# A change to a kernel

A Trainium2 kernel in raw Bass. Each change is traced through the code before it is run; then its result is given, and at the end why.

## The inputs

From the reference program:

~~~python
D_MODEL = 1024
BATCH = 1
SEQ = 256
DEPTH = 2
N_MEM = 256
HEAD_DIM = 64
MIX_WIDTH = D_MODEL
MEM_HEADS = 4
MEM_WIDTH = MEM_HEADS * HEAD_DIM
MAIN_WIDTH = MIX_WIDTH - MEM_WIDTH
SB_HEADS = MAIN_WIDTH // HEAD_DIM
CONV_WIDTH = 3
D_FF = -(-8 * D_MODEL // (3 * 256)) * 256
N_A_LAYERS = DEPTH // 2
N_B_LAYERS = DEPTH - N_A_LAYERS
BLOCK_Q = 128
EPS = 1e-6
DEPTH_2 = 1
GRID_W = 64
CTX_LEN = 256
N_MOD = 6
SGU_WIDTH = 1024
SGU_CHUNK = 128
SGU_GROUPS = 8
SGU_GROUP_DIM = SGU_WIDTH // SGU_GROUPS
GLA_HEADS = 4
GLA_KEY_DIM = D_MODEL // 2
GLA_VAL_DIM = D_MODEL
GLA_HEAD_K = GLA_KEY_DIM // GLA_HEADS
GLA_HEAD_V = GLA_VAL_DIM // GLA_HEADS
GLA_RANK = 16
GLA_GATE_NORMALIZER = 16.0
GLA_CHUNK = 64
D_FF_2 = 2816
CONV_K = 3
IN_SPLITS = (SGU_WIDTH, SGU_WIDTH, GLA_KEY_DIM, GLA_VAL_DIM, D_MODEL, D_MODEL, GLA_KEY_DIM, GLA_VAL_DIM, 2 * GLA_RANK)
D_IN = sum(IN_SPLITS)
OFF_KVG = sum(IN_SPLITS[:6])
_drawn_inputs = setup_inputs
def setup_inputs(seed=0):
    out = dict(first_inputs(seed))
    for name, value in second_inputs(seed + 1).items():
        if name != "x":
            out[name + "_2"] = value
    return out
def setup_inputs(seed=0):
    import zlib
    import numpy as np
    out = dict(_drawn_inputs(seed))
    spreads = {}
    factors = {'kv_norm': 17.176,
     'ffn_norm': 3.302,
     'mem_norm': 8.0,
     'final_norm': 2.761,
     'ctx_2': 3.027,
     'c_ctx_2': 4.365,
     'b_ada_2': 5.273,
     'sgu_ln_g_2': 26.73,
     'sgu_ln_b_2': 200.0,
     'sgu_b_2': 13.506,
     'gla_w2_2': 3.039,
     'gla_b2_2': 8.0,
     'gla_norm_g_2': 15.176,
     'ffn_conv_b_2': 64.0,
     'norm2_g_2': 5.302}
    for name, (base, spread) in spreads.items():
        noise = np.random.default_rng([zlib.crc32(name.encode()), seed]).standard_normal(out[name].shape)
        drawn = base * np.exp(spread * noise) if base else spread * noise
        out[name] = __import__('jax').numpy.asarray(drawn.astype(out[name].dtype))
    for name, factor in factors.items():
        out[name] = (out[name] * factor).astype(out[name].dtype)
    return out
~~~

## The kernel

This version passes the check below. Parts that the changes do not touch are left out, as marked.

~~~python
from contextlib import ExitStack, contextmanager
import numpy as np
import concourse.bass as bass
from concourse import mybir
P = 128
D = 1024
KC = D // P
T = 256
TT = T // P
FF = 2816
FC = FF // P
HD = 64
MAIN = 768
MC = MAIN // P
SBH = MAIN // HD
MEMH = 4
NMOD = 48
GH = 4
GCH = 64
GN = T // GCH
ROWS, COLS = 4, 64
RANK = 16
EPS = 1e-6
RING = 4
# ... lines 25 to 27 left out
ACT = mybir.ActivationFunctionType
ALU = mybir.AluOpType
AX = mybir.AxisListType.X
EN = mybir.EngineType
ENGINES = [EN.PE, EN.Activation, EN.DVE, EN.Pool, EN.SP]
FFN_SLOTS = 3 * FC
N_SLOTS = (2 * (2 + 2) + 20 + KC + FFN_SLOTS + 12 + KC + KC + FFN_SLOTS + NMOD + 13
           + 8 + 8 + 1 + 4 + 4 + 8 + 8 + 8 + 8 + 3 * KC + FFN_SLOTS)
VEC_PARTS = [("mem_norm", 8), ("mix0", 8), ("mix1", 8), ("kv", 8), ("ffn0", 8), ("ffn1", 8), ("final", 8),
             ("norm1", 8), ("norm2", 8), ("final2", 8), ("conv", 3 * MC), ("b_ada", NMOD),
             ("gla_b2", 2 * GH), ("gla_g", 8), ("fconv", 9 * FC), ("fconv_b", FC), ("c", 16)]
VEC_AT, VEC_N = {}, 0
for _name, _n in VEC_PARTS:
    VEC_AT[_name] = VEC_N
    VEC_N += _n
class Mark:
    def __init__(self, counter, n, loop):
        self.counter, self.n, self.loop = counter, n, loop
    def value(self):
        if self.loop is None:
            return self.n
        per = self.loop.per.get(self.counter, 0)
        if self.loop.open:
            return self.n + self.loop.i * per
        return self.n + (self.loop.count - 1) * per
class Counter:
    def __init__(self, sem):
        self.sem, self.n, self.loop = sem, 0, None
    def after(self, instruction):
        instruction.then_inc(self.sem, 1)
        self.n += 1
        return Mark(self, self.n, self.loop)
    def last(self):
        return Mark(self, self.n, self.loop)
class Loop:
    def __init__(self, i, count, per):
        self.i, self.count, self.per, self.open = i, count, per, True
def wait(engine, *marks):
    for m in marks:
        if m is not None:
            engine.wait_ge(m.counter.sem, m.value())
def build(nc, stream, vec, xT, memT, ctxT, sq_consts, masks, scan_mask, sgu_bc, sgu_wT, gla_w2, out):
    pe, act, dve, pool, sp = nc.tensor, nc.scalar, nc.vector, nc.gpsimd, nc.sync
    with ExitStack() as ctx:
        def sb(name, shape, dt=F32):
            return ctx.enter_context(nc.sbuf_tensor(name, shape, dt))
        def sem(name):
            return ctx.enter_context(nc.semaphore(name))
# ... lines 76 to 78 left out
        X = sb("X", [P, KC, T])
        H = (sb("H_hi", [P, KC, T], F32R), sb("H_lo", [P, KC, T], F32R))
        Y = (sb("Y_hi", [P, KC, T], F32R), sb("Y_lo", [P, KC, T], F32R))
        SQ = sb("SQ", [P, KC, T])
        RS = sb("RS", [P, 2, T])
        G = (sb("G_hi", [P, T], F32R), sb("G_lo", [P, T], F32R))
        GF = sb("GF", [P, 2, T])
# ... lines 86 to 88 left out
        V = sb("V", [P, VEC_N])
        MOD = sb("MOD", [P, NMOD, 2])
        GS = sb("GS", [P, 3, KC])
        CW = sb("CW", [P, KC, P], F32R)
        ROWS4 = sb("ROWS4", [4, 512])
        EPS_COL = sb("EPS_COL", [P, 1])[:]
        CSF = sb("CSF", [P, KC, 2])
        small = sb("small", [P, 64])
        W2 = sb("W2", [P, 512])
        LR = sb("LR", [P, T])
        ARENA = sb("ARENA", [P, 24832])
        def area(at, *shape):
            n = int(np.prod(shape))
            assert at + n <= 24832
            v = ARENA[:, at:at + n]
            if len(shape) == 1:
                return v
            names = "abc"[:len(shape)]
            return v.rearrange(f"p ({' '.join(names)}) -> p {' '.join(names)}",
                               **{names[i]: shape[i] for i in range(1, len(shape))})
        PS = ctx.enter_context(nc.psum_tensor("PS", [P, 8, 512], F32))
        loaded = [sem(f"loaded{r}") for r in range(RING)]
        s_mem, s_x, s_first, s_second = sem("mem_load"), sem("x_load"), sem("first_loads"), sem("second_loads")
        s_late = sem("late_loads")
        s_out = sem("stored")
        hi, lo, used = Counter(sem("split_hi")), Counter(sem("split_lo")), Counter(sem("slot_used"))
        cP, cA, cD, cG = (Counter(sem(f"{e}_steps")) for e in ("pe", "act", "dve", "pool"))
        counters = [hi, lo, used, cP, cA, cD, cG]
        @contextmanager
        def loop(count, slots, act_steps, dve_steps, pool_steps=0):
# ... lines 119 to 132 left out
        def refill():
            n = hi.n
            if n >= N_SLOTS:
                return
            r, this = n % RING, hi.loop
            step = 0 if this is None else this.i * this.per[hi]
            if n >= RING:
                sp.wait_ge(lo.sem, step + (n - RING + 1))
            sp.dma_start(raw[r][:], stream[n] if this is None else
                         stream[bass.ds(step + n, 1)].rearrange("a p n -> (a p) n")).then_inc(loaded[r], 16)
            act.wait_ge(loaded[r], (0 if this is None else this.i * (16 * this.per[hi] // RING))
                        + 16 * (n // RING + 1))
            if n >= RING:
                act.wait_ge(used.sem, step + (n - RING + 1))
            m = hi.after(act.activation(w_hi[r][:], raw[r][:], ACT.Copy))
            wait(dve, m)
            lo.after(dve.tensor_tensor(w_lo[r][:], raw[r][:], w_hi[r][:], ALU.subtract))
        def slot():
            n = used.n
            pe.wait_ge(lo.sem, n + 1 + (0 if used.loop is None else used.loop.i * used.loop.per[used]))
            return n % RING
        free = {b: [] for b in range(8)}
        def claim(*banks):
            for b in banks:
                wait(pe, *free[b])
                free[b] = []
        def emptied(banks, *marks):
            for b in banks:
                free[b] = list(marks)
        def mm3(o, wh, wl, xh, xl, start, stop):
            pe.matmul(o, wh, xh, start=start, stop=False, skip_group_check=True)
            pe.matmul(o, wh, xl, start=False, stop=False, skip_group_check=True)
            return pe.matmul(o, wl, xh, start=False, stop=stop, skip_group_check=True)
        def mm(o, w, x, start=True, stop=True):
            return pe.matmul(o, w, x, start=start, stop=stop, skip_group_check=True)
        def tall_slot(o, h, ready=()):
            r = slot()
            for k in range(KC):
                if ready:
                    wait(pe, ready[k])
                w = slice(k * P, (k + 1) * P)
                last = mm3(o, w_hi[r][:, w], w_lo[r][:, w], h[0][:, k], h[1][:, k], k == 0, k == KC - 1)
            return used.after(last)
        def wide_slot(outs, h, width, part):
            r = slot()
            per = D // width
            for kk in range(per):
                k = part * per + kk
                w = slice(kk * width, (kk + 1) * width)
                for t, o in enumerate(outs):
                    tk = slice(t * P, (t + 1) * P)
                    mm(o, h[0][:, k, tk], w_hi[r][:, w], k == 0, False)
                    mm(o, h[1][:, k, tk], w_hi[r][:, w], False, False)
                    last = mm(o, h[0][:, k, tk], w_lo[r][:, w], False, k == KC - 1)
            return used.after(last)
        def gain(name, c):
            at = VEC_AT[name] + c
            return V[:, at:at + 1]
        def fence(*engines):
            for e in engines:
                wait(e, cA.last(), cD.last(), cG.last())
        def run(tasks):
            while tasks:
                try:
                    next(tasks[0])
                    return
                except StopIteration:
                    tasks.pop(0)
        def finish(tasks):
            while tasks:
                run(tasks)
        def project(count, h, evac, bg=None, ready=(), bg_steps=1, then=None):
            def one(i, straight):
                b = used.n % RING
                if straight:
                    claim(b)
                m = tall_slot(PS[:, b, 0:T], h, ready if straight and i == 0 else ())
                marks = evac(i, PS[:, b, 0:T], m)
                if straight:
                    emptied([b], *marks)
                if then and i == count - 1:
                    then(i)
                refill()
                if then and i != count - 1:
                    then(i)
            k0 = 0
            if count >= 2 * RING and bg is None and not ready and then is None:
                claim(0, 1, 2, 3)
                k0 = count // RING * RING
                with loop(count // RING, RING, *[RING * s for s in evac.steps]) as i:
                    for k in range(RING):
                        one(i * RING + k, False)
                emptied(range(4), cA.last(), cD.last())
            for k in range(k0, count):
                one(k, True)
                for _ in range(bg_steps):
                    run(bg)
        def project_tokens(width, h, dst, banks, bg=None, bg_steps=1):
            claim(*banks)
            for part in range(KC * width // D):
                m = wide_slot([PS[:, b, 0:width] for b in banks], h, width, part)
                if part == KC * width // D - 1:
                    wait(act, m)
                    m = cA.after(act.activation(dst, PS[:, banks[0]:banks[1] + 1, 0:width], ACT.Copy))
                    emptied(banks, m)
                refill()
                for _ in range(bg_steps):
                    run(bg)
            return m
        def at_chunk(buf, i):
            if type(i) is int:
                return buf[:, i]
            return buf[:, bass.ds(i, 1)].rearrange("p a t -> p (a t)")
        def copy_out(buf, before=None):
            def evac(i, o, m):
                wait(act, m, before)
                return [cA.after(act.activation(at_chunk(buf, i), o, ACT.Copy))]
            evac.steps = (1, 0)
            return evac
        def split(src, dst, ready, shift=None, low=None):
            wait(act, ready)
            if shift is None:
                a = cA.after(act.activation(dst[0], src, ACT.Copy))
                if low is not None:
                    wait(pool, a, ready)
                    return cG.after(pool.tensor_tensor(dst[1], src, dst[0], ALU.subtract))
                wait(dve, a, ready)
                return cD.after(dve.tensor_tensor(dst[1], src, dst[0], ALU.subtract))
            a = cA.after(act.activation(dst[0], src, ACT.Identity, bias=shift))
            wait(dve, a, ready)
            return cD.after(dve.scalar_tensor_tensor(dst[1], src, shift, dst[0], ALU.add, ALU.subtract))
        def power(dst, src, scale, m):
            wait(act, m)
            m = cA.after(act.activation(dst, src, ACT.Ln, bias=EPS_COL, scale=scale))
            wait(act, m)
            return cA.after(act.activation(dst, dst, ACT.Exp, scale=-0.5))
        def squares(src, ready, at=SQ):
            marks = []
            for c in range(0, KC, 2):
                wait(act, *(ready[c:c + 2] if type(ready) is list else [ready]))
                m = cA.after(act.activation(at[:, c:c + 2], src[:, c:c + 2], ACT.Square))
                marks += [m, m]
            return marks
        def sum_squares(marks, b=4, at=SQ):
            claim(b)
            for k in range(KC):
                wait(pe, marks[k])
                last = mm(PS[:, b, 0:T], ONES, at[:, k], k == 0, k == KC - 1)
            return cP.after(last)
        def inverse_rms(m, dst, b=4):
            m = power(dst, PS[:, b, 0:T], 1.0 / D, m)
            emptied([b], m)
            return m
        def apply_norm(src, g, rs, m_rs, dst, shift=None, via=SQ):
            wait(dve, m_rs)
            marks, outs = [], []
            for c in range(KC + 1):
                if c < KC:
                    marks.append(cD.after(dve.scalar_tensor_tensor(via[:, c], src[:, c], g(c), rs,
                                                                   ALU.mult, ALU.mult)))
                if c:
                    k = c - 1
                    outs.append(split(via[:, k], (dst[0][:, k], dst[1][:, k]), marks[k], shift and shift(k),
                                      low="pool" if shift is None and k % 2 else None))
                yield
            return outs
        def whole(task, refills=0):
            left = KC + 1 - refills
            while True:
                left -= 1
                if refills and -refills <= left < 0:
                    refill()
                try:
                    next(task)
                except StopIteration as e:
                    return e.value
        def silu_set():
            act.preload_act_table(ACT.Silu)
        def exp_set():
            act.preload_act_table_set("natural_log_exp_and_others")
        MEM = area(0, KC, T)
        n_second = 0
        sp.dma_start(V[:], vec).then_inc(s_first, 16)
        sp.dma_start(MEM, memT).then_inc(s_mem, 16)
        sp.dma_start(consts[:], sq_consts).then_inc(s_first, 16)
        for dst, src in ((mask_sb[:], masks), (scan_m[:], scan_mask), (W2[0:RANK, :], gla_w2[0]),
                         (W2[32:32 + RANK, :], gla_w2[1])):
            pool.dma_start(dst, src).then_inc(s_second, 16)
            n_second += 16
        IDENT, ONES, TRI, SEL = consts[:, 0], consts[:, 1], consts[:, 2], consts[0:4, 3, 0:2]
# ... lines 323 to 331 left out
        exp_set()
        act.wait_ge(s_mem, 16)
        sq = squares(MEM, None)
        for _ in range(RING):
            refill()
        sp.dma_start(X[:], xT).then_inc(s_x, 16)
        def modulation(g, rows=2, cols=3, held=False):
            claim(rows)
            wait(pe, m_cw)
            for part in range(4):
                r = slot()
                for kk in range(2):
                    k = part * 2 + kk
                    w = slice(kk * 512, (kk + 1) * 512)
                    mm(PS[:, rows, :], CW[:, k], w_hi[r][:, w], k == 0, False)
                    last = mm(PS[:, rows, :], CW[:, k], w_lo[r][:, w], False, k == KC - 1)
                m = used.after(last)
                if not held:
                    refill()
            wait(act, m)
            if mod_read:
                wait(act, mod_read[-1])
            m = cA.after(act.activation(ROWS4[0:4, :], PS[0:4, rows, :], ACT.Copy))
            emptied([rows], m)
            def turn():
                claim(cols)
                wait(pe, m)
                for i in range(4):
                    last = mm(PS[:, cols, 2 * i:2 * i + 2], ROWS4[0:4, i * P:(i + 1) * P], SEL, i == 0, True)
                t = cP.after(last)
                mod_read.append(t)
                wait(dve, t)
                at = VEC_AT["b_ada"] + 4 * g
                d = cD.after(dve.tensor_tensor(
                    MOD[:, 4 * g:4 * g + 4], PS[:, cols, 0:8].rearrange("p (c b) -> p c b", b=2),
                    V[:, at:at + 4].unsqueeze(2).to_broadcast([P, 4, 2]), ALU.add))
                emptied([cols], d)
            return turn
        mod_read = []
        KM = [area(19712 + 512 * l, 2, T) for l in range(2)]
        VM = [area(20736 + 512 * l, TT, 256) for l in range(2)]
        s = sum_squares(sq)
        m_rs = inverse_rms(s, RS[:, 0])
        turn = modulation(0, rows=0, cols=1)
        turn()
        dve.wait_ge(s_mem, 16)
        pool.wait_ge(s_mem, 16)
        mem_ready = apply_norm(MEM, lambda c: gain("mem_norm", c), RS[:, 0], m_rs, Y)
        mem_ready = whole(mem_ready)
        turn = modulation(1, rows=2, cols=3)
        def first_norm():
            nonlocal h_ready
            wait(act, cD.last(), cG.last())
            act.wait_ge(s_x, 16)
            dve.wait_ge(s_x, 16)
            sq = squares(X, None)
            yield
            s = sum_squares(sq, 5)
            yield
            m_rs = inverse_rms(s, RS[:, 1], 5)
            yield
            h_ready = yield from apply_norm(X, lambda c: gain("mix0", c), RS[:, 1], m_rs, H)
        h_ready = None
        bg = [first_norm()]
        for l in range(2):
            project(2, Y, copy_out(KM[l]), bg, mem_ready if l == 0 else (), bg_steps=2)
            if l == 0:
                turn()
            m_vm = project_tokens(256, Y, VM[l], (6, 7), bg, bg_steps=2)
        finish(bg)
        def memory_attention(q, l, EX, PT, ready, bs, os, dst):
            wait(pe, ready)
            claim(*bs)
            for h in range(MEMH):
                c, o = h // 2, HD * (h % 2)
                for t in range(TT):
                    last = mm(PS[:, bs[h], t * T:(t + 1) * T], q[o:o + HD, c, t * P:(t + 1) * P],
                              KM[l][o:o + HD, c, :])
            m = cP.after(last)
            mx, nmx, sm, rc = (small[:, 8 * i:8 * i + 8] for i in range(4))
            yield
            scores = PS[:, bs[0]:bs[3] + 1, :].rearrange("p h (t m) -> p h t m", t=TT)
            wait(dve, m, cD.last())
            m = cD.after(dve.tensor_reduce(mx.rearrange("p (h t) -> p h t", h=4), scores, AX, ALU.max))
            wait(dve, m)
            m = cD.after(dve.tensor_scalar(nmx, mx, -HD ** -0.5, None, ALU.mult))
            yield
            wait(act, m)
            for h in range(MEMH):
                for t in range(TT):
                    i = 2 * h + t
                    m = cA.after(act.activation(EX[:, i], PS[:, bs[h], t * T:(t + 1) * T], ACT.Exp,
                                                bias=nmx[:, i:i + 1], scale=HD ** -0.5,
                                                accum_out=sm[:, i:i + 1]))
                yield
            emptied(bs, m)
            wait(dve, m)
            m = cD.after(dve.reciprocal(rc, sm))
            wait(dve, m)
            for i in range(8):
                m = cD.after(dve.tensor_scalar(EX[:, i], EX[:, i], rc[:, i:i + 1], None, ALU.mult))
                if i % 4 == 3:
                    yield
            wait(pe, m)
            claim(*bs)
            pts = []
            for h in range(MEMH):
                for mt in range(TT):
                    for t in range(TT):
                        last = pe.transpose(PS[:, bs[h], mt * T + t * P:mt * T + (t + 1) * P],
                                            EX[:, 2 * h + t, mt * P:(mt + 1) * P], IDENT)
                m = cP.after(last)
                wait(act, m)
                pts.append(cA.after(act.activation(PT[:, h], PS[:, bs[h]], ACT.Copy)))
                yield
            emptied(bs, pts[-1])
            claim(*os)
            for h in range(MEMH):
                wait(pe, pts[h])
                c, o = h // 2, HD * (h % 2)
                for mt in range(TT):
                    last = mm(PS[o:o + HD, os[c], 0:T], VM[l][:, mt, h * HD:(h + 1) * HD],
                              PT[:, h, mt * T:(mt + 1) * T], mt == 0, mt == 1)
                if h % 2:
                    m = cP.after(last)
                    yield
                    m = split(PS[:, os[c], 0:T], (dst[0][:, MC + c], dst[1][:, MC + c]), m)
                    emptied([os[c]], m)
                    y_ready[MC + c] = m
            yield
        y_ready = [None] * KC
        def down(ready, first=False, final=False):
            r = slot()
            wait(pe, ready)
            for c in range(KC):
                w = slice(c * P, (c + 1) * P)
                last = mm3(PS[:, 4 + c // 2, (c % 2) * T:(c % 2 + 1) * T], w_hi[r][:, w], w_lo[r][:, w],
                           G[0][:], G[1][:], first and c % 2 == 0, final)
            return used.after(last)
        def hidden(d, after_down=None):
            wait(act, after_down)
            split(GF[:, 1], (G[0][:], G[1][:]), d)
        JB = 4
        def ffn(pair, ready, steps, last_loops=0, bg=None):
            claim(0, 1, 2, 3)
            before = cD.last()
            hidden(pair(0, 0, before, ready))
            run(bg)
            claim(4, 5, 6, 7)
            before = cD.last()
            hidden(pair(1, 1, before, ()), down(before, first=True))
            refill()
            run(bg)
            loops = (FC - 2) // JB - last_loops
            with loop(loops, 3 * JB, JB * steps[0], JB * steps[1], JB * steps[2]) as i:
                for k in range(JB):
                    before = cD.last()
                    hidden(pair(i * JB + (2 + k), k % 2, before, ()), down(before))
                    refill()
            for j in range(2 + JB * loops, FC):
                before = cD.last()
                hidden(pair(j, j % 2, before, ()), down(before))
                refill()
            m = down(cD.last(), final=True)
            emptied(range(4), cA.last(), cD.last())
            refill()
            return m
        def swiglu_pair(j, parity, before, ready):
            gb, ub = 2 * parity, 2 * parity + 1
            m = tall_slot(PS[:, gb, 0:T], H, ready)
            wait(act, m, before)
            a = cA.after(act.activation(GF[:, 0], PS[:, gb, 0:T], ACT.Silu))
            refill()
            m = tall_slot(PS[:, ub, 0:T], H)
            wait(dve, m, a, before)
            d = cD.after(dve.tensor_tensor(GF[:, 1], PS[:, ub, 0:T], GF[:, 0], ALU.mult))
            refill()
            return d
        def add_down(m, scale=None):
            marks = []
            wait(dve, m)
# ... lines 513 to 525 left out
        class Residual:
            def __init__(self, scale=None):
                self.scale = scale
            def __call__(self, i, o, m):
                wait(dve, m)
                if self.scale is None:
                    d = cD.after(dve.tensor_tensor(X[:, i], o, X[:, i], ALU.add))
                else:
                    d = cD.after(dve.scalar_tensor_tensor(X[:, i], o, self.scale(i), X[:, i],
                                                          ALU.mult, ALU.add))
                self.added = d
                return [d]
            def square(self, i):
                wait(act, self.added)
                a = cA.after(act.activation(SQ[:, i], X[:, i], ACT.Square))
                wait(pool, a)
                if i:
                    wait(pool, self.sum)
                    a = cG.after(pool.tensor_tensor(SQ[:, 0], SQ[:, 0], SQ[:, i], ALU.add))
                self.sum = a
        def output_projection(y, ready, scale=None):
            fence(act)
            res = Residual(scale)
            project(KC, y, res, [], ready, then=res.square)
            claim(4)
            wait(pe, res.sum)
            return cP.after(mm(PS[:, 4, 0:T], ONES, SQ[:, 0]))
        QP = area(0, 2, T)
        CG = area(1024, MC, T)
        CU = area(5120, MC, T + 2)
        CV = area(6784, MC, T)
        m_pad = cD.after(dve.memset(CU[:, :, 0:2], 0.0))
        conv_ready = [None] * MC
        def tap3(t, c):
            at = VEC_AT["conv"] + t * MC + c
            return V[:, at:at + 1]
        def conv_input(i, o, m):
            wait(dve, m, c_ready[i])
            d = cD.after(dve.tensor_tensor(CU[:, i, 2:T + 2], o, CG[:, i], ALU.mult))
            cu_ready.append(d)
            return [d]
        def conv_taps(i):
            d = cu_ready[i]
            wait(act, d, m_pad)
            a = cA.after(act.activation(CV[:, i], CU[:, i, 0:T], ACT.Copy, scale=tap3(0, i)))
            wait(dve, a, d)
            for t in (1, 2):
                d = cD.after(dve.scalar_tensor_tensor(CV[:, i], CU[:, i, t:t + T], tap3(t, i), CV[:, i],
                                                      ALU.mult, ALU.add))
                if t == 1:
                    wait(dve, d)
            conv_ready[i] = d
        c_ready, cu_ready, gated = [], [], []
        def keep_c(i, o, m):
            wait(act, m)
            c_ready.append(cA.after(act.activation(CG[:, i], o, ACT.Copy)))
            return [c_ready[-1]]
        def gate_b(i, o, m):
            wait(dve, m, conv_ready[i])
            gated.append(cD.after(dve.tensor_tensor(CV[:, i], o, CV[:, i], ALU.mult)))
            return [gated[i]]
        def gated_split(i):
            y_ready[i] = split(CV[:, i], (Y[0][:, i], Y[1][:, i]), gated[i])
        fence(act)
        project(2, H, copy_out(QP), None, h_ready)
        bg = [memory_attention(QP, 0, area(8448, 8, T), area(10496, 4, 512), cA.last(),
                               (4, 5, 6, 7), (4, 5), Y)]
        project(MC, H, keep_c, bg)
        project(MC, H, conv_input, bg, then=conv_taps)
        project(MC, H, gate_b, bg, then=gated_split)
        finish(bg)
        s = output_projection(Y, y_ready)
        m_rs = inverse_rms(s, RS[:, 0])
        turn = modulation(2)
        ready = whole(apply_norm(X, lambda c: gain("ffn0", c), RS[:, 0], m_rs, H))
        silu_set()
        m = ffn(swiglu_pair, ready, (2, 2, 0))
        exp_set()
        KS = area(21760, MC, T)
        VS = area(23296, TT, MAIN)
        QB1 = area(0, KC, T)
        NB = 3 * P
        HG = 2
        NG = SBH // HG
        IN_FLIGHT = 3
        ZS = area(2048, IN_FLIGHT * HG, NB)
        LN = area(4352, IN_FLIGHT * HG, NB)
        AM = area(6656, SBH, NB)
        FMASK = area(11264, P)
        causal = mask_sb[:, 0]
        turn()
        fence(pool)
        pool.wait_ge(s_second, n_second)
        m_am = cG.after(pool.memset(AM.bitcast(U32), 0))
        m_fm = cG.after(pool.tensor_copy(FMASK, causal))
        x_ready = add_down(m)
        sq = squares(X, x_ready)
        turn = modulation(3)
        s = sum_squares(sq)
        m_rs = inverse_rms(s, RS[:, 0])
        turn()
        turn = modulation(4)
        h_ready = whole(apply_norm(X, lambda c: gain("mix1", c), RS[:, 0], m_rs, H))
        def kv_norm():
            nonlocal kv_ready
            fence(dve)
            kv_ready = yield from apply_norm(X, lambda c: gain("kv", c), RS[:, 0], m_rs, Y)
        turn()
        fence(act)
        kv_ready = None
        bg = [kv_norm()]
        project(2, H, copy_out(QB1[:, MC:KC]), bg, h_ready, bg_steps=2)
        bg.append(memory_attention(QB1[:, MC:KC], 1, area(11392, 8, T), area(13440, 4, 512), cA.last(),
                                   (4, 5, 6, 7), (4, 5), H))
        project(MC, H, copy_out(QB1), bg, bg_steps=2)
        m_q = cA.last()
        def in_flight(g):
            g = g % IN_FLIGHT
            return slice(g * HG, (g + 1) * HG)
# ... lines 645 to 722 left out
        def stick_output():
            for c in range(MC):
                b = 4 + c // 2
                if c % 2 == 0:
                    claim(b)
                wait(pe, am[c * 2 // HG])
                for i in range(2):
                    h, o = 2 * c + i, HD * i
                    ot = PS[o:o + HD, b, (c % 2) * T:(c % 2 + 1) * T]
                    mm(ot, VS[:, 0, h * HD:(h + 1) * HD], AM[:, h, 0:T], c % 2 == 0, False)
                    last = mm(ot[:, P:T], VS[:, 1, h * HD:(h + 1) * HD], AM[:, h, T:NB], False, True)
                m = cP.after(last)
                if c % 2:
                    y = (H[0][:, c - 1:c + 1], H[1][:, c - 1:c + 1])
                    m = split(PS[:, b].rearrange("p (c t) -> p c t", c=2), y, m)
                    emptied([b], m)
                    y_ready[c - 1] = y_ready[c] = m
                yield
        k_marks = []
        def keep_k(i, o, m):
            wait(act, m)
            k_marks.append(cA.after(act.activation(KS[:, i], o, ACT.Copy)))
            return [k_marks[-1]]
# ... lines 746 to 748 left out
        project(MC, Y, keep_k, bg, kv_ready, bg_steps=2)
        project_tokens(512, Y, VS[:, :, 0:512], (0, 1), bg, 2)
        m_v = project_tokens(256, Y, VS[:, :, 512:768], (2, 3), bg, 2)
        finish(bg)
        wait(pe, m_v)
        bg = [stick_output()]
        finish(bg)
        CTX = area(4096, KC, T)
        n_late = 0
        fence(act)
        BC = area(20736, 3, D)
        WS = area(23808, KC, P)
        for dst, src in ((CTX, ctxT), (BC, sgu_bc), (WS, sgu_wT)):
            act.dma_start(dst, src).then_inc(s_late, 16)
            n_late += 16
        s = output_projection(H, y_ready)
        m_rs = inverse_rms(s, RS[:, 0])
        turn = modulation(5)
        ready = whole(apply_norm(X, lambda c: gain("ffn1", c), RS[:, 0], m_rs, H))
        turn()
        SH1, SC1, G1, SH2, SC2, G2 = (lambda c, b=0, k=k: MOD[:, 8 * k + c, b:b + 1] for k in range(6))
        def scaled_gain(i, k, b, name):
            at = VEC_AT[name]
            wait(dve, cD.last())
            return cD.after(dve.scalar_tensor_tensor(GS[:, i], MOD[:, 8 * k:8 * k + 8, b], 1.0,
                                                     V[:, at:at + 8], ALU.add, ALU.mult))
        scaled_gain(0, 1, 1, "norm1")
        m_gs = scaled_gain(1, 1, 0, "norm1")
        CSQ = area(6144, KC, T)
        for e in (act, dve):
            e.wait_ge(s_late, n_late)
        wait(act, m_gs)
        sq = squares(CTX, None, CSQ)
        s = sum_squares(sq, 5, CSQ)
        m_rs = inverse_rms(s, RS[:, 1], 5)
        wait(dve, m_gs)
        ctx_ready = whole(apply_norm(CTX, lambda c: GS[:, 0, c:c + 1], RS[:, 1], m_rs, Y,
                                     lambda c: SH1(c, 1), CSQ))
        silu_set()
        m_down = ffn(swiglu_pair, ready, (2, 2, 0))
        exp_set()
        UB, VSB = area(0, KC, T), area(2048, TT, D)
        RB, GA = area(4096, KC, T), area(6144, KC, T)
        GB = area(8192, KC, T)
        KB, QB, VB = area(10240, GH, T), area(11264, GH, T), area(12288, TT, D)
        QD = area(14336, 2, GH, T)
        KI, KD = area(0, 2, GH, T), area(2048, 2, GH, T)
        CKI, CKD = area(6144, 2, GH, T), area(8192, 2, GH, T)
        ST = [area(at, 2 * GH, 256) for at in (16384, 18432, 0, 10240)]
        SC = KD
        LA = SQ[:].rearrange("p (d h) t -> p d h t", d=2)
        KDT = SQ[:].rearrange("p c (a t) -> p (c a) t", a=2)
        def flat(ap):
            return ap.rearrange("p h t -> p (h t)")
        def lr_out(i, o, m):
            wait(act, m)
            return [cA.after(act.activation(LR[:], o, ACT.Copy))]
        def values(h, bg, steps=1):
            project_tokens(512, h, VB[:, :, 0:512], (0, 1), bg, steps)
            return project_tokens(512, h, VB[:, :, 512:1024], (2, 3), bg, steps)
        def block1_end():
# ... lines 810 to 816 left out
            m_rs = inverse_rms(s, RS[:, 0])
            wait(dve, m_rs)
            marks = []
            for c in range(KC):
# ... lines 821 to 831 left out
        bg = [block1_end()]
        run(bg)
        project(1, Y, lr_out, bg, bg_steps=2)
        m_lr = cA.last()
        project(GH, Y, copy_out(KB), bg, bg_steps=2)
# ... lines 837 to 927 left out
        bg = [context_states()]
# ... lines 929 to 932 left out
        finish(bg)
        def spatial_gating():
            fence(act)
            fence(dve)
            m = cA.after(act.activation(VSB[:, 0], VSB[:, 0], ACT.Gelu))
            m = cA.after(act.activation(VSB[:, 1], VSB[:, 1], ACT.Gelu))
            yield
            mu = cA.after(act.activation(UB[:, 0:4], UB[:, 0:4], ACT.Gelu))
            mu = cA.after(act.activation(UB[:, 4:8], UB[:, 4:8], ACT.Gelu))
            exp_set()
            wait(dve, m)
            st = small[:, 0:24].rearrange("p (t a s) -> p t a s", t=2, a=2)
            mv = small[:, 24:28].rearrange("p (t a) -> p t a", t=2)
# ... lines 946 to 956 left out
            for t in range(TT):
# ... lines 958 to 960 left out
                m = cD.after(dve.tensor_tensor(VSB[:, t], VSB[:, t], BC[:, 0], ALU.mult))
                yield
                wait(dve, m)
                m = cD.after(dve.tensor_tensor(VSB[:, t], VSB[:, t], BC[:, 1], ALU.add))
                yield
            wait(pe, m)
            pe.wait_ge(s_late, n_late)
            for c in range(KC):
                b = 4 + c // 2
                if c % 2 == 0:
                    claim(b)
                for t in range(TT):
                    last = mm(PS[:, b, (c % 2) * T + t * P:(c % 2) * T + (t + 1) * P],
# ... lines 974 to 992 left out
        bg = [spatial_gating()]
# ... lines 994 to 1001 left out
        DEC = small[:, 32:64].rearrange("p (d h n) -> p d h n", d=2, h=GH)
        def linear_attention():
# ... lines 1004 to 1044 left out
            SCF = SC.rearrange("p d h (t c) -> p d (h t) c", t=TT)
# ... lines 1046 to 1141 left out
        def ob_split(hh):
            two = slice(2 * hh, 2 * hh + 2)
            m = split(SQ[:, two], (H[0][:, two], H[1][:, two]), obs[hh])
            ob_ready.extend([m, m])
        states, obs, ob_ready, silu_r, head_bank = [None], [], [], [], 3
        def branch_a(i, o, m):
            wait(dve, m, sg)
            return [cD.after(dve.tensor_tensor(GA[:, i], o, GA[:, i], ALU.mult))]
        bg = [linear_attention()]
# ... lines 1151 to 1158 left out
            m = cD.after(dve.scalar_tensor_tensor(RB[:, c], RB[:, c], gain("gla_g", c), GB[:, c],
                                                  ALU.mult, ALU.mult))
        silu_r.append(m)
        wait(act, m)
        project(KC, H, copy_out(GB), bg)
        m_gb = cA.last()
        project(KC, Y, branch_a, bg, y_ready)
        m_a = cD.last()
        finish(bg)
        turn = modulation(6)
        wait(act, m_gb)
        sgb = cA.after(act.activation(GB, GB, ACT.Sigmoid))
        exp_set()
        turn()
        def branch_b(i, o, m):
            wait(dve, m, sgb)
            d = cD.after(dve.tensor_tensor(GB[:, i], o, GB[:, i], ALU.mult))
            wait(dve, d, m_a)
            e = cD.after(dve.tensor_tensor(GB[:, i], GA[:, i], GB[:, i], ALU.add))
            merged.append(e)
            return [d]
        def merged_split(i):
            y_ready[i] = split(GB[:, i], (Y[0][:, i], Y[1][:, i]), merged[i])
        merged = []
        project(KC, H, branch_b, [], ob_ready, then=merged_split)
        s = output_projection(Y, y_ready, scale=lambda c: G1(c))
        m_rs = inverse_rms(s, RS[:, 0])
        for g in (7, 8, 9):
            turn = modulation(g)
            turn()
        scaled_gain(2, 4, 0, "norm2")
        wait(dve, cD.last())
        wait(act, cD.last())
        ready = whole(apply_norm(X, lambda c: GS[:, 2, c:c + 1], RS[:, 0], m_rs, H, lambda c: SH2(c)))
        for g in (10, 11):
            turn = modulation(g)
            turn()
        IMG = area(0, ROWS + 2, COLS + 2)
        ACC = area(512, 2, ROWS, COLS)
        fence(dve)
        cD.after(dve.memset(IMG, 0.0))
        act.preload_act_table(ACT.Gelu)
        def column(name, j):
            at = VEC_AT[name]
            return V[:, at + j:at + j + 1] if type(j) is int else V[:, bass.ds(j + at, 1)]
        def tap(t, j):
            return column("fconv", j + t * FC)
# ... lines 1206 to 1237 left out
        m_rs = inverse_rms(s, RS[:, 0])
        wait(dve, m_rs)
        OUT = area(0, KC, T)
        for c in range(KC):
            m = cD.after(dve.scalar_tensor_tensor(OUT[:, c], X[:, c], gain("final2", c), RS[:, 0],
                                                  ALU.mult, ALU.mult))
            if c % 4 == 3:
                wait(sp, m)
                sp.dma_start(out[:, c - 3:c + 1], OUT[:, c - 3:c + 1]).then_inc(s_out, 16)
        sp.wait_ge(s_out, 2 * 16)
def _tall(w, first, count):
    return w[:, first * P:(first + count) * P].reshape(KC, P, count, P).transpose(2, 1, 0, 3).reshape(count, P, D)
def _wide(w, first, width):
    per = D // width
    return w[:, first:first + width].reshape(KC // per, per, P, width).transpose(0, 2, 1, 3) \
        .reshape(KC // per, P, D)
def _ffn(gate, up, down):
    g, u, d = _tall(gate, 0, FC), _tall(up, 0, FC), down.reshape(FC, P, D)
    parts = [g[0:1], u[0:1]]
    for j in range(1, FC):
        parts += [g[j:j + 1], u[j:j + 1], d[j - 1:j]]
    return parts + [d[FC - 1:]]
def _fm(a):
    return np.ascontiguousarray(a.T.reshape(-1, P, a.shape[0]).transpose(1, 0, 2))
def _cols(v):
    v = v.reshape(-1, v.shape[-1])
    return v.reshape(v.shape[0], -1, P).transpose(2, 0, 1).reshape(P, -1)
def layout(i):
    w_ada = i["w_ada_2"][0]
    ada = [_wide(w_ada, g * 512, 512) for g in range(NMOD // 4)]
    a_in, w_in, kv, b_in = i["a_in"][0], i["w_in_2"][0], i["w_kv_shared"], i["b_in"][0]
    at = np.cumsum([0, 8, 8, 4, 8, 8, 8, 4, 8])
# ... lines 1270 to 1277 left out
    parts = [ada[0], ada[1]]
# ... lines 1279 to 1282 left out
    parts += [ada[3], ada[4], _tall(b_in, MC, 2), _tall(b_in, 0, MC), _tall(kv, 0, MC), _wide(kv, MAIN, 512),
              _wide(kv, MAIN + 512, 256), _tall(i["w_o"][1], 0, KC), ada[5]]
    parts += _ffn(i["w_gate"][1], i["w_up"][1], i["w_down"][1])
    parts += [lr, _tall(w_in, k, 4)] + values
    parts += [_tall(w_in, u, 8), _wide(w_in, vs * P, 512), _wide(w_in, vs * P + 512, 512)]
    parts += [lr, _tall(w_in, k, 4), _tall(w_in, q, 4)] + values
    parts += [_tall(w_in, r, 24), _tall(i["w_br_a_2"][0], 0, KC), ada[6]]
    parts += [_tall(i[n][0], 0, KC) for n in ("w_br_b_2", "w_o_2")]
    parts += ada[7:]
    parts += _ffn(up[:, :FF], up[:, FF:], i["ffn_w_down_2"][0])
    stream = np.concatenate(parts)
    assert stream.shape == (N_SLOTS, P, D), stream.shape
    c2 = np.stack([i["c_2"][0], i["c_ctx_2"]])
    vec = {
        "mem_norm": _cols(i["mem_norm"]), "mix0": _cols(i["mix_norm"][0]), "mix1": _cols(i["mix_norm"][1]),
# ... lines 1298 to 1319 left out
def kernel(**inputs):
    import concourse.bacc as bacc
    from concourse.bass_utils import run_bass_kernel_spmd
    arrays = layout({k: np.asarray(v) for k, v in inputs.items()})
    nc = bacc.Bacc("TRN2", target_bir_lowering=False, num_devices=1, dynamic_dma_scratch_size=1024)
    args = [nc.dram_tensor(k, a.shape, mybir.dt.from_np(a.dtype), kind="ExternalInput").ap()
            for k, a in arrays.items()]
    out = nc.dram_tensor("outT", (P, KC, T), F32, kind="ExternalOutput").ap()
    build(nc, *args, out)
    r = run_bass_kernel_spmd(nc, [arrays], core_ids=[0])
    got = r.results[0]["outT"]
    return np.ascontiguousarray(got.transpose(2, 1, 0).reshape(1, T, D))
~~~

## The check

Each version is built for the chip and then run in the instruction-level simulator with its race detector on. The run must end, and the outputs must be finite and agree with the reference within bounds. A version can fail by a data race, a semaphore race, a deadlock, NaN or inf, wrong values, a read of memory that it has not written, or a refusal by the build. The simulator fills memory that was never written with NaN and refuses most reads of bytes that still belong to an earlier tile.

## Change 1, to the kernel above

~~~diff
--- before.py
+++ after.py
@@ -109,7 +109,7 @@
         PS = ctx.enter_context(nc.psum_tensor("PS", [P, 8, 512], F32))
         loaded = [sem(f"loaded{r}") for r in range(RING)]
         s_mem, s_x, s_first, s_second = sem("mem_load"), sem("x_load"), sem("first_loads"), sem("second_loads")
-        s_late = sem("late_loads")
+        s_ctx, s_late = sem("ctx_load"), sem("sgu_loads")
         s_out = sem("stored")
         hi, lo, used = Counter(sem("split_hi")), Counter(sem("split_lo")), Counter(sem("slot_used"))
         cP, cA, cD, cG = (Counter(sem(f"{e}_steps")) for e in ("pe", "act", "dve", "pool"))
@@ -335,7 +335,7 @@
         for _ in range(RING):
             refill()
         sp.dma_start(X[:], xT).then_inc(s_x, 16)
-        def modulation(g, rows=2, cols=3, held=False):
+        def modulation(g, rows=2, cols=3, held=False, bg=None):
             claim(rows)
             wait(pe, m_cw)
             for part in range(4):
@@ -348,14 +348,14 @@
                 m = used.after(last)
                 if not held:
                     refill()
-            wait(act, m)
-            if mod_read:
-                wait(act, mod_read[-1])
-            m = cA.after(act.activation(ROWS4[0:4, :], PS[0:4, rows, :], ACT.Copy))
-            emptied([rows], m)
+                if part < 3:
+                    run(bg)
             def turn():
+                wait(act, m, *mod_read[-1:])
+                a = cA.after(act.activation(ROWS4[0:4, :], PS[0:4, rows, :], ACT.Copy))
+                emptied([rows], a)
                 claim(cols)
-                wait(pe, m)
+                wait(pe, a)
                 for i in range(4):
                     last = mm(PS[:, cols, 2 * i:2 * i + 2], ROWS4[0:4, i * P:(i + 1) * P], SEL, i == 0, True)
                 t = cP.after(last)
@@ -366,14 +366,14 @@
                     MOD[:, 4 * g:4 * g + 4], PS[:, cols, 0:8].rearrange("p (c b) -> p c b", b=2),
                     V[:, at:at + 4].unsqueeze(2).to_broadcast([P, 4, 2]), ALU.add))
                 emptied([cols], d)
-            return turn
+                yield
+            return turn()
         mod_read = []
         KM = [area(19712 + 512 * l, 2, T) for l in range(2)]
         VM = [area(20736 + 512 * l, TT, 256) for l in range(2)]
         s = sum_squares(sq)
         m_rs = inverse_rms(s, RS[:, 0])
-        turn = modulation(0, rows=0, cols=1)
-        turn()
+        whole(modulation(0, rows=0, cols=1))
         dve.wait_ge(s_mem, 16)
         pool.wait_ge(s_mem, 16)
         mem_ready = apply_norm(MEM, lambda c: gain("mem_norm", c), RS[:, 0], m_rs, Y)
@@ -396,7 +396,7 @@
         for l in range(2):
             project(2, Y, copy_out(KM[l]), bg, mem_ready if l == 0 else (), bg_steps=2)
             if l == 0:
-                turn()
+                whole(turn)
             m_vm = project_tokens(256, Y, VM[l], (6, 7), bg, bg_steps=2)
         finish(bg)
         def memory_attention(q, l, EX, PT, ready, bs, os, dst):
@@ -543,10 +543,12 @@
                     wait(pool, self.sum)
                     a = cG.after(pool.tensor_tensor(SQ[:, 0], SQ[:, 0], SQ[:, i], ALU.add))
                 self.sum = a
-        def output_projection(y, ready, scale=None):
+        def output_projection(y, ready, scale=None, bg=()):
             fence(act)
             res = Residual(scale)
-            project(KC, y, res, [], ready, then=res.square)
+            bg = list(bg)
+            project(KC, y, res, bg, ready, then=res.square, bg_steps=2)
+            finish(bg)
             claim(4)
             wait(pe, res.sum)
             return cP.after(mm(PS[:, 4, 0:T], ONES, SQ[:, 0]))
@@ -596,10 +598,10 @@
         finish(bg)
         s = output_projection(Y, y_ready)
         m_rs = inverse_rms(s, RS[:, 0])
-        turn = modulation(2)
-        ready = whole(apply_norm(X, lambda c: gain("ffn0", c), RS[:, 0], m_rs, H))
+        turn = modulation(2, rows=6, cols=7, held=True)
+        ready = whole(apply_norm(X, lambda c: gain("ffn0", c), RS[:, 0], m_rs, H), 4)
         silu_set()
-        m = ffn(swiglu_pair, ready, (2, 2, 0))
+        m = ffn(swiglu_pair, ready, (2, 2, 0), bg=[turn])
         exp_set()
         KS = area(21760, MC, T)
         VS = area(23296, TT, MAIN)
@@ -613,7 +615,6 @@
         AM = area(6656, SBH, NB)
         FMASK = area(11264, P)
         causal = mask_sb[:, 0]
-        turn()
         fence(pool)
         pool.wait_ge(s_second, n_second)
         m_am = cG.after(pool.memset(AM.bitcast(U32), 0))
@@ -623,18 +624,21 @@
         turn = modulation(3)
         s = sum_squares(sq)
         m_rs = inverse_rms(s, RS[:, 0])
-        turn()
-        turn = modulation(4)
-        h_ready = whole(apply_norm(X, lambda c: gain("mix1", c), RS[:, 0], m_rs, H))
+        whole(turn)
+        turn = modulation(4, rows=6, cols=7, held=True)
+        h_ready = whole(apply_norm(X, lambda c: gain("mix1", c), RS[:, 0], m_rs, H), 4)
         def kv_norm():
             nonlocal kv_ready
             fence(dve)
             kv_ready = yield from apply_norm(X, lambda c: gain("kv", c), RS[:, 0], m_rs, Y)
-        turn()
         fence(act)
+        CTX, CSQ = area(15488, KC, T), area(17536, KC, T)
+        fence(sp)
+        sp.dma_start(CTX, ctxT).then_inc(s_ctx, 16)
         kv_ready = None
         bg = [kv_norm()]
         project(2, H, copy_out(QB1[:, MC:KC]), bg, h_ready, bg_steps=2)
+        bg[:] = [turn] + bg
         bg.append(memory_attention(QB1[:, MC:KC], 1, area(11392, 8, T), area(13440, 4, 512), cA.last(),
                                    (4, 5, 6, 7), (4, 5), H))
         project(MC, H, copy_out(QB1), bg, bg_steps=2)
@@ -753,39 +757,44 @@
         wait(pe, m_v)
         bg = [stick_output()]
         finish(bg)
-        CTX = area(4096, KC, T)
-        n_late = 0
+        SH1, SC1, G1, SH2, SC2, G2 = (lambda c, b=0, k=k: MOD[:, 8 * k + c, b:b + 1] for k in range(6))
+        def scaled_gain(i, k, b, name):
+            at = VEC_AT[name]
+            return cD.after(dve.scalar_tensor_tensor(GS[:, i], MOD[:, 8 * k:8 * k + 8, b], 1.0,
+                                                     V[:, at:at + 8], ALU.add, ALU.mult))
+        def context_norm():
+            nonlocal ctx_ready
+            wait(dve, cD.last())
+            scaled_gain(0, 1, 1, "norm1")
+            m_gs = scaled_gain(1, 1, 0, "norm1")
+            for e in (act, dve):
+                e.wait_ge(s_ctx, 16)
+            wait(act, m_gs)
+            sq = squares(CTX, None, CSQ)
+            yield
+            claim(5)
+            for k in range(KC):
+                wait(pe, sq[k])
+                last = mm(PS[:, 5, 0:T], ONES, CSQ[:, k], k == 0, k == KC - 1)
+                if k % 4 == 3:
+                    s = cP.after(last)
+                    yield
+            m_rs = inverse_rms(s, RS[:, 1], 5)
+            wait(dve, m_gs)
+            ctx_ready = yield from apply_norm(CTX, lambda c: GS[:, 0, c:c + 1], RS[:, 1], m_rs, Y,
+                                              lambda c: SH1(c, 1), CSQ)
+        ctx_ready = None
         fence(act)
         BC = area(20736, 3, D)
         WS = area(23808, KC, P)
-        for dst, src in ((CTX, ctxT), (BC, sgu_bc), (WS, sgu_wT)):
+        for dst, src in ((BC, sgu_bc), (WS, sgu_wT)):
             act.dma_start(dst, src).then_inc(s_late, 16)
-            n_late += 16
-        s = output_projection(H, y_ready)
+        s = output_projection(H, y_ready, bg=[context_norm()])
         m_rs = inverse_rms(s, RS[:, 0])
-        turn = modulation(5)
-        ready = whole(apply_norm(X, lambda c: gain("ffn1", c), RS[:, 0], m_rs, H))
-        turn()
-        SH1, SC1, G1, SH2, SC2, G2 = (lambda c, b=0, k=k: MOD[:, 8 * k + c, b:b + 1] for k in range(6))
-        def scaled_gain(i, k, b, name):
-            at = VEC_AT[name]
-            wait(dve, cD.last())
-            return cD.after(dve.scalar_tensor_tensor(GS[:, i], MOD[:, 8 * k:8 * k + 8, b], 1.0,
-                                                     V[:, at:at + 8], ALU.add, ALU.mult))
-        scaled_gain(0, 1, 1, "norm1")
-        m_gs = scaled_gain(1, 1, 0, "norm1")
-        CSQ = area(6144, KC, T)
-        for e in (act, dve):
-            e.wait_ge(s_late, n_late)
-        wait(act, m_gs)
-        sq = squares(CTX, None, CSQ)
-        s = sum_squares(sq, 5, CSQ)
-        m_rs = inverse_rms(s, RS[:, 1], 5)
-        wait(dve, m_gs)
-        ctx_ready = whole(apply_norm(CTX, lambda c: GS[:, 0, c:c + 1], RS[:, 1], m_rs, Y,
-                                     lambda c: SH1(c, 1), CSQ))
+        turn = modulation(5, rows=6, cols=7, held=True)
+        ready = whole(apply_norm(X, lambda c: gain("ffn1", c), RS[:, 0], m_rs, H), 4)
         silu_set()
-        m_down = ffn(swiglu_pair, ready, (2, 2, 0))
+        m_down = ffn(swiglu_pair, ready, (2, 2, 0), bg=[turn])
         exp_set()
         UB, VSB = area(0, KC, T), area(2048, TT, D)
         RB, GA = area(4096, KC, T), area(6144, KC, T)
@@ -964,7 +973,7 @@
                 m = cD.after(dve.tensor_tensor(VSB[:, t], VSB[:, t], BC[:, 1], ALU.add))
                 yield
             wait(pe, m)
-            pe.wait_ge(s_late, n_late)
+            pe.wait_ge(s_late, 2 * 16)
             for c in range(KC):
                 b = 4 + c // 2
                 if c % 2 == 0:
@@ -1162,14 +1171,21 @@
         wait(act, m)
         project(KC, H, copy_out(GB), bg)
         m_gb = cA.last()
+        for g in (6, 7, 8):
+            turn = modulation(g, bg=bg)
+            run(bg)
+            whole(turn)
         project(KC, Y, branch_a, bg, y_ready)
         m_a = cD.last()
         finish(bg)
-        turn = modulation(6)
+        turn = modulation(9)
+        whole(turn)
         wait(act, m_gb)
         sgb = cA.after(act.activation(GB, GB, ACT.Sigmoid))
         exp_set()
-        turn()
+        wait(dve, cD.last())
+        scaled_gain(2, 4, 0, "norm2")
+        m_gs = cD.last()
         def branch_b(i, o, m):
             wait(dve, m, sgb)
             d = cD.after(dve.tensor_tensor(GB[:, i], o, GB[:, i], ALU.mult))
@@ -1182,17 +1198,13 @@
         merged = []
         project(KC, H, branch_b, [], ob_ready, then=merged_split)
         s = output_projection(Y, y_ready, scale=lambda c: G1(c))
+        wait(dve, m_gs)
+        wait(act, m_gs)
         m_rs = inverse_rms(s, RS[:, 0])
-        for g in (7, 8, 9):
-            turn = modulation(g)
-            turn()
-        scaled_gain(2, 4, 0, "norm2")
-        wait(dve, cD.last())
-        wait(act, cD.last())
-        ready = whole(apply_norm(X, lambda c: GS[:, 2, c:c + 1], RS[:, 0], m_rs, H, lambda c: SH2(c)))
-        for g in (10, 11):
-            turn = modulation(g)
-            turn()
+        turn = modulation(10, held=True)
+        ready = whole(apply_norm(X, lambda c: GS[:, 2, c:c + 1], RS[:, 0], m_rs, H, lambda c: SH2(c)), 4)
+        whole(turn)
+        whole(modulation(11))
         IMG = area(0, ROWS + 2, COLS + 2)
         ACC = area(512, 2, ROWS, COLS)
         fence(dve)
@@ -1286,9 +1298,9 @@
     parts += [lr, _tall(w_in, k, 4)] + values
     parts += [_tall(w_in, u, 8), _wide(w_in, vs * P, 512), _wide(w_in, vs * P + 512, 512)]
     parts += [lr, _tall(w_in, k, 4), _tall(w_in, q, 4)] + values
-    parts += [_tall(w_in, r, 24), _tall(i["w_br_a_2"][0], 0, KC), ada[6]]
+    parts += [_tall(w_in, r, 24), *ada[6:9], _tall(i["w_br_a_2"][0], 0, KC), ada[9]]
     parts += [_tall(i[n][0], 0, KC) for n in ("w_br_b_2", "w_o_2")]
-    parts += ada[7:]
+    parts += ada[10:]
     parts += _ffn(up[:, :FF], up[:, FF:], i["ffn_w_down_2"][0])
     stream = np.concatenate(parts)
     assert stream.shape == (N_SLOTS, P, D), stream.shape
~~~

### Trace

1. Hunks in order.
 - Semaphores: `s_late` becomes `s_ctx` and `s_late`.
 - `modulation`: gains `bg`. The ROWS4 copy and `emptied([rows])` move into `turn`, now a generator. Calls become `whole(...)`.
 - `output_projection`: takes `bg`, two steps per slot.
 - Block 0: modulation 2 held, banks 6 and 7, its turn in `ffn`.
 - Block 1: modulation 4 held, its turn at the front of `bg`. CTX and CSQ move to 15488 and 17536, CTX loaded by SP on `s_ctx`.
 - Context norm: becomes a generator inside `output_projection`, bank 5. BC and WS remain on `s_late`. The old block with its act and dve waits on `s_late` goes.
 - Modulation 5: held, turn in `ffn`.
 - `spatial_gating`: `pe.wait_ge(s_late, 2 * 16)`.
 - Modulations 6 to 10 and `scaled_gain(2, ...)`: moved. `layout` reordered to `ada[6:9]`, `w_br_a`, `ada[9]`, then `ada[10:]`.

2. Does the generator keep its marks? Inside `turn`, `m` is only read, so it is the closure's last `used.after(last)`; `a`, `t`, `d`, `last` are local. ROWS4 is rewritten after `wait(act, m, *mod_read[-1:])`, so the earlier PE reader is done. `whole(turn)` runs to StopIteration. The body precedes its single `yield`, so the claim and emptying of the column bank happen in one step.

3. Held refills. `whole(task, 4)` starts with left = 9 - 4 = 5. Trips 1 to 5 give left 4 to 0. Trips 6 to 9 give -1 to -4, each calling `refill()`. Trip 10 gives -5 and ends. That is four refills for four consumed slots. Each refill waits `used` at n - 3, and those increments are already emitted by the held modulation. Ring balance holds for modulations 2, 4, 5 and 10.

4. Does a late row evacuation leave a bank claimed twice?
 - Modulation 1 holds bank 2. Modulations 0 and 1 used 8 slots, so `project(2, Y, ...)` takes banks 8 % 4 = 0 and 1, and `first_norm` takes 5. `whole(turn)` then frees 2 before the `project_tokens` on 6 and 7. No clash.
 - Modulation 2 holds bank 6 through an `apply_norm` that uses no bank. In `ffn`, `claim(0, 1, 2, 3)` and pair 0 come first, then `run(bg)` empties 6 and 7, then `claim(4, 5, 6, 7)` waits those marks. The second `run(bg)` meets StopIteration and pops. Modulation 5 is the same.
 - Modulation 3 holds bank 2 across a `sum_squares` on bank 4 only.
 - Modulation 4 holds bank 6 over `project(2, H, ...)` and four steps of `kv_norm`, none touching 6. `bg[:] = [turn] + bg` puts the turn ahead of attention's `claim(*bs)` on 4 to 7.

5. Modulations 6, 7, 8 hold bank 2 while `run(bg)` steps `linear_attention`, whose body is partly left out, `head_bank` starting at 3. Its bank use cannot be read; nothing is concluded from it.

6. Stream order. Consumption is: last projection of the r group, modulations 6, 7, 8, `branch_a`, modulation 9, `branch_b`, output, 10, 11. `layout` now gives `_tall(w_in, r, 24)`, `ada[6:9]`, `w_br_a`, `ada[9]`, `w_br_b`, `w_o`, `ada[10:]`. These agree, and the slot count is unchanged.

7. MOD readers. `scaled_gain(0, 1, ...)` reads columns 8 to 15, written by g = 2 and 3, both emitted before, with `wait(dve, cD.last())` in front. SH1 needs g = 0, 1. `scaled_gain(2, 4, ...)` reads 32 to 39, from g = 8, 9, after `whole(turn)` of 9. SH2 needs 6 and 7, and G1 needs 4 and 5. `wait(act, m_gs)` covers the bias reads.

8. CTX and CSQ space. Attention's PT ends at 13440 + 2048 = 15488. CTX is 15488 to 17536 and CSQ ends at 19584, below KM at 19712. `fence(sp)` precedes the load. The readers have `e.wait_ge(s_ctx, 16)` on act and dve.

9. `context_norm` in the projection. It takes 1 step for squares, 2 for the matmuls, 9 for `apply_norm`, and ends on the 13th of 8 × 2 = 16 runs, so `ctx_ready` is set. Bank 5's group stays open over yields, but the projection uses banks 0 to 3, and `first_mm` clears only its own bank. CSQ is rewritten by dve after `m_rs`, which follows the last PE read. Y[0] is rewritten by act after act waited for the K and V projections that read Y. Every wait names an instruction emitted earlier, so no cycle appears.

10. Removed block: list its waits. The old code had
 `for e in (act, dve): e.wait_ge(s_late, n_late)`
with n_late = 48, so both engines had waited for CTX, BC and WS together. The new loop waits `s_ctx` only. Who now waits for BC and WS?

11. Writers: `act.dma_start(dst, src).then_inc(s_late, 16)` for BC at 20736 to 23808 and WS at 23808 to 24832. Readers: in `spatial_gating`, DVE runs
 `dve.tensor_tensor(VSB[:, t], VSB[:, t], BC[:, 0], ALU.mult)` and then an `ALU.add` with `BC[:, 1]`.
The only printed wait on `s_late` is `pe.wait_ge(s_late, 2 * 16)`, placed after `wait(pe, m)` where m is the last of those DVE adds. PE is ordered after the load, so WS is covered; DVE reads BC before PE ever waits.

12. Could another path order it? `fence(dve)` at the top of `spatial_gating` waits `cA.last(), cD.last(), cG.last()`, which count ACT, DVE and Pool instructions, not the DMA. ACT issued the DMA, but the Trainium skill's DMA page says the full completion semaphore is what shows that data has landed; later act instructions say nothing. No other engine waits `s_late` in printed lines.

13. Could a left-out line hold the wait (946-956, 958-960)? A line using `n_late` would now lack its assignment and would have to appear in the diff; only the PE line does. The old code had no need of a second DVE wait. The printed lines leave the BC read unordered.

14. Timing: a full FFN separates load and read, so the bytes are likely in place and the values right. The order is still missing, which is what the race detector tests. Fault ranking: the DVE read of BC against the DMA write is independent of schedule; step 5's unseen banks are only possible. The forecast is a data race on BC.

Verdict before the run: it fails with a data race (chance of passing: 6 in 100).

### Result

The version failed with a data race.

~~~text
RaceCondition: Single-core race (core 0)
READ(ARENA) without proper synchronization with prior op WRITE(ARENA) that updates sgu_loads to 16, but this READ only waited on sgu_loads >= 0. The prior op is SDMA packets on HWDGE queue of Activation (qActDynamicHW) engines 0,1,2,3,4,5,6,7,8,9,10,11,12,13,14,15 (#0 on engine 0).
Prior Instruction I-4224 : ACT DMACopy wait:S[pool_steps]>=29 out=[dt.float32@ARENA_set+20736:[[24832, 128], [1, 3072]]] in=[dt.float32@sgu_bc_set:[[3072, 128], [1, 3072]]] queue=qActDynamicHW mode=Copy oob_is_err=True cce_op=AluOpType.bypass single_packet=False ant_dge_precooked=True  update:S[sgu_loads]+=16
Current Instruction I-6917 : DVE TensorTensor wait:S[dve_steps]>=374 out=[dt.float32@ARENA_set+2048:[[24832, 128], [1, 1024]]] in=[dt.float32@ARENA_set+2048:[[24832, 128], [1, 1024]], dt.float32@ARENA_set+20736:[[24832, 128], [1, 1024]]] op=AluOpType.mult  update:S[dve_steps]++1
~~~

## Trying a fix

Steps 10 to 13 found this fault. I-4224 is the ACT load of BC at ARENA 20736, counted on `sgu_loads`; I-6917 is the DVE multiply by `BC[:, 0]`, which waited on `sgu_loads` >= 0. A repair can make DVE wait for both loads, 32, before that multiply.

~~~diff
--- before.py
+++ after.py
@@ -944,4 +944,5 @@
             fence(act)
             fence(dve)
+            dve.wait_ge(s_late, 2 * 16)
             m = cA.after(act.activation(VSB[:, 0], VSB[:, 0], ACT.Gelu))
             m = cA.after(act.activation(VSB[:, 1], VSB[:, 1], ACT.Gelu))
~~~

The DVE wait for 32 precedes the reads of BC in the queue, and 32 is the full count of the two ACT loads, so neither can be unfinished. The loads depend on nothing later, so no deadlock arises. PE keeps its own wait for WS. The remaining risk is a second fault hidden behind this one, chiefly bank use in the left-out body of `linear_attention` beside modulations 6 to 8, or later reuse of the loaded space. Chance of passing: 80 in 100.

The patched version passed the check.

The run confirms that the DVE wait for 32 closes the reported race and that no second fault showed; the patched version was not run on a chip. The patch cures the fault and keeps the separate `s_ctx`. It gives up only the overlap of DVE's work between `fence(dve)` and the first `BC` read with the loads. The wait could also stand directly before the loop `for t in range(TT):` that multiplies by `BC[:, 0]`, if left-out lines 946 to 956 do not read `BC`; that placement was not run.

## Why change 1 failed

The rule is on the Trainium skill's DMA page: only the full completion count shows that the data has landed. Before the change, the removed `for e in (act, dve): e.wait_ge(s_late, n_late)` supplied that order, since its 48 counted CTX, `BC` and `WS` together.

On a chip nothing orders the read either, so stale `BC` is possible; a whole feed-forward block lies between load and read, so harm is unlikely in practice. Not run.

The trace in hindsight. The trace's forecast of a data race on `BC` was right, by the true cause. Steps 10 to 12 decided it, and they hold. The result settles step 13's doubt: no left-out line held the wait.

Step 5 rested on left-out lines, as did step 13 until the result. The patched version has the same `run(bg)` calls while bank 2 is held, and it passed, so step 5's doubt did not show in the simulator.

To carry over. When a change splits one load semaphore in two and removes a wait, list every buffer that wait covered and, for each engine reading one, find what orders its first read after the load: in most cases its own wait for the full count of the semaphore that now counts the load, or a wait on an instruction that another engine runs after such a wait.
